# A change to a kernel

A Trainium2 kernel in raw Bass. Each change is traced through the code before it is run; then its result is given, and at the end why.

## The inputs

From the reference program:

~~~python
D_MODEL = 1024
BATCH = 1
SEQ = 512
DEPTH = 1
DEC_BATCH = 8
DEC_SEQ = 8
PAST_LEN = 1024
PAGE_SIZE = 128
GLA_HEADS = 4
GLA_DK = 64
GLA_DV = 128
GLA_GATE_RANK = 16
GLA_TAU = 16.0
GLA_CHUNK = 64
NSA_HEADS = 8
NSA_KV_HEADS = 2
NSA_GROUP = NSA_HEADS // NSA_KV_HEADS
NSA_HD = 64
CMP_LEN = 32
CMP_STRIDE = 16
SEL_BLOCK = 64
N_SEL = 8
WINDOW = 512
NSA_QBLOCK = 128
N_EXPERTS = 32
TOP_K = 4
D_EXPERT = 1024
SWIGLU_LIMIT = 7.0
SWIGLU_ALPHA = 1.702
MOE_BLOCK = 128
RMS_EPS = 1e-6
NEG_INF = -1e30
FORCE_SCORE = 1e4
GLA_QK_WIDTH = GLA_HEADS * GLA_DK
GLA_WIDTH = GLA_HEADS * GLA_DV
NSA_WIDTH = NSA_HEADS * NSA_HD
NSA_KV_WIDTH = 2 * NSA_KV_HEADS * NSA_HD
IN_SPLITS = (GLA_QK_WIDTH, GLA_QK_WIDTH, GLA_WIDTH, GLA_WIDTH, GLA_GATE_RANK,
             NSA_WIDTH, NSA_KV_WIDTH, NSA_KV_WIDTH, NSA_KV_WIDTH, 3 * NSA_HEADS)
D_IN = sum(IN_SPLITS)
MIX_WIDTH = GLA_WIDTH + NSA_WIDTH
kernel_name = "hymba_gla_nsa_moe_adaln_step"
~~~

The reference program's inputs, by name, type and shape:

~~~text
x_prompt: float32 [1, 512, 1024]
x_sample: float32 [8, 8, 1024]
c_prompt: float32 [1, 1024]
c_sample: float32 [8, 1024]
cache_cmp: float32 [1, 80, 128, 2, 2, 64]
cache_sel: float32 [1, 80, 128, 2, 2, 64]
state_win: float32 [1, 8, 512, 2, 2, 64]
state_gla: float32 [1, 8, 4, 64, 128]
page_table: int32 [8, 8]
w_ada: float32 [1, 1024, 6144]
b_ada: float32 [1, 6144]
g_mix: float32 [1, 1024]
g_ffn: float32 [1, 1024]
w_in: float32 [1, 1024, 2856]
w_a2: float32 [1, 16, 256]
b_a: float32 [1, 256]
g_gla: float32 [1, 128]
phi_pe: float32 [1, 2, 32, 64]
phi_w: float32 [1, 2, 2048, 64]
w_out: float32 [1, 1024, 1024]
w_router: float32 [1, 1024, 32]
b_router: float32 [1, 32]
w_gate: float32 [1, 32, 1024, 1024]
b_gate: float32 [1, 32, 1024]
w_up: float32 [1, 32, 1024, 1024]
b_up: float32 [1, 32, 1024]
w_down: float32 [1, 32, 1024, 1024]
b_down: float32 [1, 32, 1024]
g_final: float32 [1024]
~~~

## The kernel

This version passes the check below. Parts that the changes do not touch are left out, as marked.

~~~python
from contextlib import ExitStack
import numpy as np
import concourse.bass as bass
from concourse import mybir
F32 = mybir.dt.float32
F32R = mybir.dt.float32r
BF16 = mybir.dt.bfloat16
I32 = mybir.dt.int32
U32 = mybir.dt.uint32
ALU = mybir.AluOpType
ACT = mybir.ActivationFunctionType
AX = mybir.AxisListType
# ... lines 13 to 15 left out
SEQ = 512
NSEQ, TS = 8, 8
NTOK = SEQ + NSEQ * TS
TILES = [(t * P, P) for t in range(SEQ // P)] + [(SEQ, NSEQ * TS)]
# ... lines 20 to 23 left out
KVH, GRP, HD = 2, 4, 64
NE, TOPK, DE = 32, 4, 1024
BLK = 128
NSLOT = (NTOK * TOPK + NE * (BLK - 1)) // BLK
# ... lines 28 to 30 left out
ARENA = 53200
# ... lines 32 to 37 left out
DIN = C_NG + 3 * KVH * GRP
# ... lines 39 to 44 left out
def constants():
    p = np.arange(P)[:, None]
    cols, parts, at = {}, [], 0
# ... lines 48 to 56 left out
    tok = np.arange(NSEQ * TS)[None, :]
# ... lines 58 to 67 left out
    put("gla_s", ((p // TS == tok // TS) & (p <= tok)).astype(np.float32))
    b2, t8 = p // 64, p % TS
    put("same_q", ((p // 32 == c // 32) & (p % TS == c % TS)).astype(np.float32))
    put("new_keys", np.concatenate([np.where((tok // TS == 2 * i + b2) & (tok % TS <= t8), 0, NEG)
                                    for i in range(NSEQ // 2)], 1))
    put("win_old", np.where(np.arange(TS)[None, :] > t8, 0, NEG))
    blk = np.arange(NCMP_P)[None, :]
    put("cmp_p", np.concatenate([np.where(blk * GAPS + 2 * GAPS - 1 <= t * P + p, 0, NEG)
                                 for t in range(SEQ // P) for _ in range(KVH)], 1))
    put("seq_of", (p // TS == np.arange(NSEQ)[None, :]).astype(np.float32))
    n_b = at - n_a
    pos = np.arange(NTOK)[None, :]
    put("scan", np.broadcast_to(np.where(pos < SEQ, pos % CHUNK != 0, pos % TS != 0), (P, NTOK)).astype(np.float32))
    return cols, np.ascontiguousarray(np.concatenate(parts, 1), np.float32), n_a, n_b
CONST_COLS, CONST_ARRAY, N_CONST_A, N_CONST_B = constants()
class Core:
    def __init__(self, nc, ctx, io):
        self.nc, self.ctx, self.io = nc, ctx, io
        self.arena_at = (nc.sbuf_base + 31) // 32 * 32
        self.arena = ctx.enter_context(nc.sbuf_tensor("arena", [P, ARENA], F32))
# ... lines 88 to 90 left out
    def sem(self, name, carry=False):
        s = self.nc.alloc_semaphore(name=name)
        (self.carried if carry else self.sems).append(s)
        return s
# ... lines 95 to 100 left out
    def take(self, words):
        at = self.top
        self.top += (words + 7) // 8 * 8
        return self.arena[:, at:at + words]
    def const(self, name):
        at, n = CONST_COLS[name]
        return self.consts[:, at:at + n]
class Stack:
    def __init__(self, core, at, end, tensor=None):
        self.tensor, self.at, self.end = core.arena if tensor is None else tensor, at, end
    def take(self, words):
        at = self.at
        self.at += (words + 7) // 8 * 8
        assert self.at <= self.end, (self.at, self.end)
        return self.tensor[:, at:at + words]
def linker(engine, sem, count=None):
# ... lines 117 to 125 left out
def project(core):
# ... lines 127 to 129 left out
    own = Stack(core, core.z0, ARENA)
# ... lines 131 to 134 left out
    early = [core.arena[:, own.at + i * 4 * D:own.at + (i + 1) * 4 * D].rearrange("p (k n) -> p k n", k=2) for i in range(4)]
    own.take(2 * CH)
    hTh, hTl = (core.named(name, own.at + i * KT * NTOK, KT * NTOK).rearrange("p (k n) -> p k n", k=KT)
                for i, name in enumerate(("hT_high", "hT_low")))
    own.take(2 * KT * NTOK)
    hS = core.named("sample_rows", own.at, KT * (NTOK - SEQ)).rearrange("p (k n) -> p k n", k=KT)
# ... lines 141 to 148 left out
    hT = core.named("hT_full", core.pf + 3 * D, KT * NTOK).rearrange("p (k n) -> p k n", k=KT)
    low0 = [core.named(f"first_low{i}", core.pf + at, 4 * CW).rearrange("p (k n) -> p k n", k=4)
            for i, at in enumerate((ST * DIN - 4 * CW, NT * DIN - 4 * CW))]
    late = [core.arena[:, i * 2 * D:(i + 1) * 2 * D] for i in range(2)]
# ... lines 153 to 182 left out
    core.s_const = s_const
    core.mod_d = nc.dram_tensor("modulation", [9, 6 * D], F32).ap()
    core.s_modout = core.sem("mod_out", carry=True)
    def loads_of(c):
        return c // 3 + (0 if c % 3 == 0 else 1)
    with nc.Block() as block:
# ... lines 189 to 287 left out
        def _(dve):
# ... lines 289 to 323 left out
            for n in range(4):
                rows = slice(64 * (n % 2), 64 * (n % 2) + 64)
# ... lines 326 to 334 left out
            def full(kt):
                s = hT[:, kt, SEQ:NTOK].rearrange("p (b t) -> p b t", t=TS)
                dve.tensor_scalar(hT[:, kt, 0:SEQ], hT[:, kt, 0:SEQ], scaleT[:, kt, 0:1], shiftT[:, kt, 0:1], ALU.mult, ALU.add)
                link(dve.tensor_tensor(s, s, bcast(scaleT[:, kt, 1:9], 2, TS), ALU.mult))
                dve.tensor_tensor(hS[:, kt, :].rearrange("p (b t) -> p b t", t=TS), s, bcast(shiftT[:, kt, 1:9], 2, TS), ALU.add
# ... lines 340 to 356 left out
            for i in range(STEPS):
                c, t = divmod(i, ST)
                if i == STEPS - 1:
                    dve.wait_ge(s_mod, 2)
                    for b in (1, 2):
                        for j in range(4):
                            rows = slice(32 * j, 32 * j + 9)
# ... lines 364 to 373 left out
        def _(pe):
# ... lines 375 to 416 left out
            for kt in range(KT):
                for h in range(2):
                    rows = slice(64 * h, 64 * h + 64)
# ... lines 420 to 473 left out
QN, KSF, KWF, GQF, GKF, GAF, NF = 0, 4, 5, 6, 8, 10, 11
def gla(core):
    nc, io, ps = core.nc, core.io, core.psum
    proj, feat, mix = core.proj, core.feat, core.mix
    ident = core.const("ident")
    own = Stack(core, core.z0, core.z1 - 2 * DV - NSEQ * 2 * DV)
    CH = SEQ // CHUNK
    scan = own.take(NTOK)
    e1, e2, cum, qd, kinv, kend = (own.take(2 * NTOK).rearrange("p (j n) -> p j n", j=2) for _ in range(6))
# ... lines 483 to 489 left out
    top = Stack(core, own.end, core.z1)
# ... lines 491 to 498 left out
    s_out = core.s_state_out = core.sem("state_out", carry=True)
    s_zero, s_ga, s_gac = (core.sem(n) for n in ("gla_zeroed", "gate_rank_ps", "gate_rank_copied"))
# ... lines 501 to 508 left out
    core.s_kvout = core.sem("kv_stored", carry=True)
    core.n_kvout = 0
    def queries(bank, t0, n, h, e):
        q = ps[64 * e:64 * e + 64, bank, :].rearrange("p (i n) -> p i n", i=4)
        return feat[64 * h:64 * h + 64, QN + e:QN + GRP:2, t0:t0 + n], q[:, 2 * h:2 * h + 2, 0:n]
# ... lines 514 to 534 left out
    half = [slice(0, 64), slice(64, 128)]
    with nc.Block() as block:
        @block.sync
        def _(sp):
# ... lines 539 to 548 left out
            for h in range(KVH):
                rows = slice(64 * h, 64 * h + 64)
# ... lines 551 to 562 left out
            for b in range(NSEQ):
                sp.dma_start(io["out_8"][0, b, SEQ - TS:SEQ].rearrange("t c h d -> t (c h d)"),
                             proj[TS * b:TS * b + TS, ST, C_KW:C_KW + 256]).then_inc(core.s_kvout, 16)
            sp.dma_start(io["out_8"][0, :, 0:SEQ - TS].rearrange("b t c h d -> b (t c h d)"),
                         io["state_win"][0, :, TS:SEQ].rearrange("b t c h d -> b (t c h d)")).then_inc(core.s_kvout, 16)
# ... lines 568 to 577 left out
        def _(pool):
            pool.memset(att, 0.0).then_inc(s_zero, 1)
            pool.memset(qdb, 0.0).then_inc(s_zero, 1)
            pool.wait_ge(s_zero, 2)
            pool.memset(proj[64:P, ST, C_GV:C_GV + 512], 0.0).then_inc(s_zero, 1)
            pool.wait_ge(core.s_pageno, 16)
            pool.wait_ge(s_zero, 3)
            pool.memset(r4, 1.0).then_inc(s_zero, 1)
# ... lines 586 to 588 left out
        def _(pe):
# ... lines 590 to 615 left out
            for j in range(2):
                w = wa2[0:GRANK, j * P:(j + 1) * P]
                pe.matmul(ps[:, 6 + j, :], w, feat[0:GRANK, GAF, 0:SEQ], start=True, stop=True).then_inc(s_z, 1)
                pe.matmul(ps[:, 5, j * 64:j * 64 + 64], w, feat[0:GRANK, GAF, SEQ:NTOK],
# ... lines 620 to 646 left out
            def outputs(t):
                pe.wait_ge(s_s, 2 * t + 1)
                for j in range(2):
                    for e in range(2):
                        for i, r in enumerate(half):
                            pe.matmul(out_at(t, e)[r, j, :], att[:, e, t, j, r], v_of(t, slice(0, P), 2 * j + e),
# ... lines 653 to 679 left out
            rows = slice(0, NSEQ * TS)
            for j in range(2):
                for e in range(2):
                    pe.matmul(out_at(ST, e)[:, j, :], att[:, e, ST, j, 0:NSEQ * TS], v_of(ST, slice(0, P), 2 * j + e),
# ... lines 684 to 692 left out
            for b in range(NSEQ):
# ... lines 694 to 697 left out
                for j in range(2):
                    for e in range(2):
                        last = pe.matmul(update_b_at(b)[half[e], j, :], kb[0:NSEQ * TS, b, j * P + 64 * e:j * P + 64 * e + 64],
# ... lines 701 to 707 left out
        def _(act):
            link = linker(act, s_act)
            def move_queries(t):
                t0, n = TILES[t]
                act.wait_ge(s_ft, 2 * t + 1)
                for h in range(KVH):
# ... lines 714 to 731 left out
            act.activation(dec[:, :, 8:16], cum[:, :, SEQ + TS - 1:NTOK:TS], ACT.Exp, scale=g16).then_inc(s_e, 1)
# ... lines 733 to 754 left out
        def _(dve):
            link = linker(dve, s_dve)
            def move_rest(t):
                t0, n = TILES[t]
                dve.wait_ge(s_ft, 2 * t + 2)
                dve.tensor_copy(feat[:, 4:8, t0:t0 + n],
                                ps[:, 2 * (t % 2) + 1, :].rearrange("p (i n) -> p i n", i=4)[:, :, 0:n]).then_inc(s_fd, 1)
            def move_keys(t0, n, count):
                bank = KEYS[t0][0]
                dve.wait_ge(s_fc, count)
                if n == 2:
                    dst = feat[:, GKF:GKF + 2, t0 * P:(t0 + 2) * P].rearrange("p j (t n) -> p t j n", t=2)
                    dve.tensor_copy(dst, ps[:, bank, :].rearrange("p (t j n) -> p t j n", t=2, j=2)).then_inc(s_fcd, 1)
                else:
                    dve.tensor_copy(feat[:, GKF:GKF + 2, SEQ:NTOK], keys_at(ST)[:, :, 0:64]).then_inc(s_fcd, 1)
            dve.wait_ge(s_ga, ST)
            dve.tensor_copy(feat[0:GRANK, GAF, 0:SEQ], ps[0:GRANK, 6, :]).then_inc(s_gac, 1)
            dve.wait_ge(s_ga, NT)
            dve.tensor_copy(feat[0:GRANK, GAF, SEQ:NTOK], ps[0:GRANK, 7, 0:64]).then_inc(s_gac, 1)
# ... lines 774 to 778 left out
            for j in range(2):
                dve.tensor_scalar(e2[:, j, SEQ:NTOK], ps[:, 5, j * 64:j * 64 + 64], ba[:, j:j + 1], None, ALU.add).then_inc(s_zc, 1)
# ... lines 781 to 791 left out
            for a, b, c in ((0, SEQ, CHUNK), (SEQ, NTOK, TS)):
# ... lines 793 to 804 left out
            dve.tensor_tensor(kend, kend, feat[:, GKF:GKF + 2, :], ALU.mult).then_inc(s_kend, 1)
            dve.wait_ge(s_e1, 1)
            dve.scalar_tensor_tensor(qd, feat[:, GQF:GQF + 2, :], DK ** -0.5, e1, ALU.mult, ALU.mult).then_inc(s_qd, 1)
            dve.wait_ge(s_e, 1)
            dve.tensor_tensor(kinv, feat[:, GKF:GKF + 2, :], e2, ALU.mult).then_inc(s_kinv, 1)
            dve.wait_ge(s_zero, 3)
            dve.wait_ge(s_qd, 1)
            for j in range(2):
                diag = qdb[:, j].rearrange("p b (c n) -> p (b c) n", n=TS)[:, 0::NSEQ + 1, :]
                last = dve.tensor_copy(diag, qd[:, j, SEQ:NTOK].rearrange("p (b n) -> p b n", n=TS))
# ... lines 815 to 864 left out
            dve.wait_ge(s_zero, 4)
# ... lines 866 to 878 left out
def page_buffers(core):
    own = Stack(core, 0, core.z_consts)
    core.phi = own.take(2 * GAPS * P).rearrange("p (c l n) -> p c l n", c=2, l=GAPS)
    early = own.take(SLOTS // 2 * 512).rearrange("p (u n) -> p u n", u=SLOTS // 2)
    core.pages = [early[:, i, :] for i in range(SLOTS // 2)]
    core.pe_in = own.take(P)
    core.page_no = own.take(64).bitcast(I32)
    core.r4 = own.take(2 * GH * NT).rearrange("p (a t h) -> p a t h", a=2, t=NT)
    core.s_phi, core.s_pageno = (core.sem(n, carry=True) for n in ("phi_in", "page_numbers_in"))
    core.s_page = [[core.sem(f"page_in{i}_{u}", carry=True) for u in range(2)] for i in range(SLOTS)]
# ... lines 889 to 895 left out
def compress(core):
    nc, io, ps = core.nc, core.io, core.psum
    proj, ident = core.proj, core.const("ident")
    own = Stack(core, core.z0, core.z1)
    NB = NCMP_S
    core.kc = own.take((NSEQ + 1) * NB).rearrange("p (s n) -> p s n", n=NB)
    core.vc = own.take((NSEQ + 1) * P).rearrange("p (s n) -> p s n", n=P)
    kc, vc = core.kc, core.vc
    core.z_att = own.at
    phi, pe_in = core.phi, core.pe_in
    late = own.take(SLOTS // 2 * 512).rearrange("p (u n) -> p u n", u=SLOTS // 2)
    core.pages = pages = core.pages + [late[:, i, :] for i in range(SLOTS // 2)]
# ... lines 908 to 945 left out
    with nc.Block() as block:
# ... lines 947 to 963 left out
        def _(pe):
# ... lines 965 to 987 left out
            def accumulate(half, upto):
                pe.wait_ge(s_tra, (upto + 1) // 2)
                pe.wait_ge(s_trd, upto // 2)
                for c in range(2):
                    for l in range(GAPS):
                        for h in range(KVH):
                            if half == 1 and l == 0:
                                pe.wait_ge(s_whole, 2 * c + h + 1)
                            rows = slice(64 * h, 64 * h + 64)
# ... lines 997 to 1009 left out
        def _(act):
            def copy(o, s):
                return act.activation(o, s, ACT.Copy)
            def move_half(half):
                n = subs(half)
                for g in range(4):
# ... lines 1016 to 1019 left out
                    to, of = slice(64 * h, 64 * h + 64), slice(64 * (1 - h), 64 * (1 - h) + 64)
# ... lines 1021 to 1051 left out
        def _(dve):
            def add_halves(half):
                n = subs(half)
                for g in range(4):
                    c, h = divmod(g, 2)
                    dve.wait_ge(s_part, 4 * half + g + 1)
                    rows = slice(64 * h, 64 * h + 64)
# ... lines 1059 to 1087 left out
def past_buffers(core):
    core.z_past = core.z1 - 4 * PAST // PAGE * 256 - 64
    top = Stack(core, core.z_past, core.z1)
    core.table = top.take(64).bitcast(I32)
    core.sel = top.take(4 * PAST // PAGE * 256).rearrange("p (u k n) -> p u k n", u=4, k=PAST // PAGE)
    core.win = core.proj[:, 0:ST, 0:SEQ // P * 256].rearrange("p u (k n) -> p u k n", k=SEQ // P)
    core.s_table = core.sem("table2_in", carry=True)
    more = core.feat.rearrange("p i n -> p (i n)")[:, GQF * NTOK:GQF * NTOK + 2 * SEQ // P * 256]
    core.more_win = more.rearrange("p (u k n) -> p u k n", u=2, k=SEQ // P)
    core.s_sel = [core.sem(f"sel_in{i}", carry=True) for i in range(HELD)]
    core.s_win = [core.sem(f"old_win_in{i}", carry=True) for i in range(HELD)]
# ... lines 1099 to 1109 left out
def load_past(core, eng, b, pages):
    cache = core.io["cache_sel"].rearrange("a n t c h d -> (a n) t (c h d)")
    old_win = core.io["state_win"].rearrange("a b (k p) c h d -> (a b) p k (c h d)", p=P)
    for k, page in enumerate(pages):
        eng.dma_start(past_page(core, b, k), cache[bass.ds(page, 1), :, :].rearrange("n t c -> (n t) c")
                      ).then_inc(core.s_sel[b % HELD], 16)
    eng.dma_start(past_window(core, b), old_win[b]).then_inc(core.s_win[b % HELD], 16)
def prompt_attention(core):
    nc, io, ps = core.nc, core.io, core.psum
    proj, feat, mix, ident, kc, vc = core.proj, core.feat, core.mix, core.const("ident"), core.kc, core.vc
    past_buffers(core)
    own = Stack(core, core.z_att, core.z_past)
    core.gates = own.take(NT * 24).rearrange("p (t n) -> p t n", t=NT)
    core.identb = own.take(P // 2).bitcast(BF16)
# ... lines 1124 to 1129 stand in the diff
    pc = own.take(2 * KVH * NCMP_P).rearrange("p (u h n) -> p u h n", u=2, h=KVH)
    pT = own.take(2 * KVH * SEQ).rearrange("p (b h n) -> p b h n", b=2, h=KVH)
    pTc = own.take(KVH * P).rearrange("p (h n) -> p h n", h=KVH)
    oT = own.take(3 * P).rearrange("p (b n) -> p b n", b=3)
    mx = own.take(2 * 6).rearrange("p (u n) -> p u n", u=2)
    su = own.take(2 * 6).rearrange("p (u n) -> p u n", u=2)
    co = own.take(2 * 6).rearrange("p (u n) -> p u n", u=2)
    tmp = own.take(6 * HD).rearrange("p (b n) -> p b n", b=6)
    NU = (SEQ // P) * GRP
    SC = HD ** -0.5
    NR = 5
    BACK, TURN, OUT, CMP = 4, 5, 7, 3 * P
    s_zero, s_prep, s_ge = core.sem("prompt_kzc_zeroed"), core.sem("prompt_prep"), core.sem("gates_exp")
    s_scc, s_sc = core.sem("prompt_cmp_scores"), [core.sem("prompt_sel_scores"), core.sem("prompt_win_scores")]
# ... lines 1144 to 1148 left out
    def keys_of(u):
        return (u // GRP + 1) * P
# ... lines 1151 to 1153 left out
            eng.wait_ge(s_pta, 2 * u + r // 2)
        else:
            eng.wait_ge(s_ptd, 3 * u + (0, 1, 3).index(r) + 1)
    def move(eng, u, r, copy):
        k = NR * u + r
        eng.wait_ge(s_pt, k + 1)
        if r == 0:
            return copy(pTc[0:NCMP_P], ps[0:NCMP_P, TURN + k % 2, 0:KVH * P].rearrange("p (h n) -> p h n", h=KVH))
        b, h = divmod(r - 1, KVH)
        return copy(pT[:, b, h, 0:keys_of(u)], ps[:, TURN + k % 2, 0:keys_of(u)])
    with nc.Block() as block:
        @block.gpsimd
        def _(pool):
# ... lines 1167 to 1172 stand in the diff
        @block.sync
        def _(sp):
            sp.dma_start(core.table[0:1, 0:NSEQ * PAST // PAGE],
                         core.io["page_table"].rearrange("b n -> (b n)").unsqueeze(0)).then_inc(core.s_table, 16)
            sp.wait_ge(core.s_table, 16)
            for b in range(0, HELD, 2):
                load_past(core, sp, b, past_numbers(core, sp, b))
        @block.scalar
        def _(act):
            def copy(o, s):
                return act.activation(o, s, ACT.Copy)
            act.activation(gates[:, 0:ST, :], proj[:, 0:ST, C_NG:C_NG + 24], ACT.Exp, scale=-1.0)
            act.activation(gates[0:64, ST, :], proj[0:64, ST, C_NG:C_NG + 24], ACT.Exp, scale=-1.0).then_inc(s_ge, 1)
            def exp_cmp(u):
                act.wait_ge(s_mc, u + 1)
                for h in range(KVH):
# ... lines 1189 to 1191 left out
            def exps(u, b):
                nk = keys_of(u)
                act.wait_ge(s_m[b], u + 1)
                for h in range(KVH):
# ... lines 1196 to 1216 left out
        def _(dve):
            link = linker(dve, s_dve)
            dve.wait_ge(s_zero, 2)
            for h in range(KVH):
                rows = slice(64 * h, 64 * h + 64)
                dve.tensor_copy(kzc[rows, h * NCMP_P:(h + 1) * NCMP_P], kc[rows, NSEQ, 0:NCMP_P])
            dve.tensor_copy(identb, ident)
            at = 0
            for name in ("causal", "new_keys", "win_old", "cmp_p"):
                m = core.const(name)
                dve.tensor_copy(maskb[:, at:at + m.shape[1]], m)
                at += m.shape[1]
            for h in range(2):
                here, there = slice(64 * h, 64 * h + 64), slice(64 * (1 - h), 64 * (1 - h) + 64)
# ... lines 1231 to 1236 stand in the diff
                m = mx[:, u % 2, 0:2]
                dve.wait_ge(s_scc, u + 1)
                if u >= 2:
                    dve.wait_ge(s_pc, u - 1)
                link(dve.tensor_reduce(m, ps[:, BACK, CMP:CMP + KVH * NCMP_P].rearrange("p (h n) -> p h n", h=KVH), AX.X, ALU.max))
                negated(m).then_inc(s_mc, 1)
            def maxima(u, b):
                m = mx[:, u % 2, 2 + 2 * b:4 + 2 * b]
                dve.wait_ge(s_sc[b], u + 1)
                if u >= 2:
                    dve.wait_ge(s_p[b], u - 1)
                link(dve.tensor_reduce(m, ps[:, 2 * b:2 * b + 2, 0:keys_of(u)], AX.X, ALU.max))
                negated(m).then_inc(s_m[b], 1)
            def factors(u):
                t, g = divmod(u, GRP)
# ... lines 1252 to 1256 left out
                gv = gates[:, t, :].rearrange("p (h g b) -> p b h g", h=KVH, g=GRP)[:, :, :, g]
                cv = c.rearrange("p (b h) -> p b h", h=KVH)
                link(dve.tensor_tensor(cv, cv, gv, ALU.mult))
            def finish(u):
                t, g = divmod(u, GRP)
# ... lines 1262 to 1265 left out
                dst = mix[:, t, 512:1024].rearrange("p (h g d) -> p g h d", h=KVH, g=GRP)[:, g]
# ... lines 1267 to 1288 left out
        def _(pe):
            cmp_at = P + 256 + 8
            def query(u, rows=slice(0, P)):
                t, g = divmod(u, GRP)
                return feat[rows, QN + g, t * P:(t + 1) * P]
            def score_cmp(u):
                t = u // GRP
# ... lines 1296 to 1299 left out
                out = ps[:, BACK, CMP:CMP + KVH * NCMP_P]
# ... lines 1301 to 1303 left out
            def scores(u, b):
# ... lines 1305 to 1307 left out
                half = [slice(0, 64), slice(64, 128)]
                for h in range(KVH):
                    pe.matmul(ps[:, 2 * b + h, 0:nk], query(u, half[h]), feat[half[h], (KSF, KWF)[b], 0:nk],
                              start=True, stop=False)
                for i in range(2):
                    for h in range(KVH):
# ... lines 1314 to 1317 left out
            def to_key_major(u, r):
# ... lines 1319 to 1321 left out
                if r == 0:
                    pe.wait_ge(s_pc, u + 1)
                    for h in range(KVH):
                        last = pe.transpose(ps[0:NCMP_P, TURN + k % 2, h * P:(h + 1) * P], pc[:, u % 2, h, :], ident)
                else:
                    b, h = divmod(r - 1, KVH)
                    pe.wait_ge(s_p[b], u + 1)
                    for kb in range(u // GRP + 1):
# ... lines 1330 to 1332 left out
            def values(u):
                if u >= 1:
                    pe.wait_ge(s_oc, u)
                nb = u // GRP + 1
                moved(pe, NR * u)
                for h in range(KVH):
                    pe.matmul(ps[64 * h:64 * h + 64, OUT, 0:P], vc[0:NCMP_P, NSEQ, h * HD:(h + 1) * HD], pTc[0:NCMP_P, h, :],
                              start=True, stop=True)
                for b in range(2):
# ... lines 1342 to 1344 left out
                    for kb in range(nb):
                        for h in range(KVH):
# ... lines 1347 to 1375 left out
def output_buffers(core):
    row = core.pf + 2 * D
    places = [row, row + DIN, row + 2 * DIN] + [row + 3 * DIN + 512 * i for i in range(KT - 3)]
    wout0 = [core.arena[:, at:at + 512] for at in places]
    y0 = [core.arena[:, core.z1 + NT * D + 512 * t:core.z1 + NT * D + 512 * (t + 1)] for t in range(ST)]
    at = core.z1 - 2 * PAST // PAGE * 256
    wout1 = core.arena[:, at:core.z1].rearrange("p (k n) -> p k n", k=KT)
    return wout0, wout1, y0
def sample_attention(core):
    nc, io, ps = core.nc, core.io, core.psum
    proj, feat, mix, ident, kc, vc = core.proj, core.feat, core.mix, core.const("ident"), core.kc, core.vc
    gates, identb, maskb = core.gates, core.identb, core.maskb
    own = Stack(core, core.z_samp, core.z1 - 4 * PAST // PAGE * 256 - 64)
    low = Stack(core, 0, core.z_consts)
    s_vin, s_win = core.s_sel, core.s_win
    NP, R = PAST // PAGE, NSEQ * TS
# ... lines 1392 to 1398 stand in the diff
    ss = [low.take(NKS) for _ in range(2)]
    ws = [low.take(NKW) for _ in range(2)]
    fresh = own.take(NU * 2 * R).rearrange("p (i b n) -> p i b n", i=NU, b=2)
    pc = own.take(NU * 64).rearrange("p (i n) -> p i n", i=NU)
    pT = own.take(16 * P).rearrange("p (k n) -> p k n", k=16)
    im, sc, sc2, bm = (own.take(NU * 16).rearrange("p (i n) -> p i n", i=NU) for _ in range(4))
    v8 = own.take(NU * 8).rearrange("p (i n) -> p i n", i=NU)
    mxc, suc, coc = (own.take(NU) for _ in range(3))
    mx, su, co = (own.take(NU * 2).rearrange("p (i b) -> p i b", b=2) for _ in range(3))
    res = feat[:, GAF, 0:2 * P].rearrange("p (u n) -> p u n", u=2)
    core.nsa_d = nsa_d = nc.dram_tensor("nsa_rows", [KVH, GRP, NSEQ, TS, HD], F32).ap()
    gate_d = nc.dram_tensor("gate_rows", [R, 24], F32).ap()
    A, W, O, F, T0 = 0, 2, 3, 4, 5
    CMP, IMP = 0, 3 * P
    core.wout0, core.wout1, core.y0 = output_buffers(core)
    wout0, wout1, y0 = core.wout0, core.wout1, core.y0
    core.s_right = [core.sem(f"w_out_right_in{a}", carry=True) for a in range(2)]
    LEFT = KT // 2
    rounds = [("k", 0, r) for r in range(6)] + [("k", 1, r) for r in range(6)]
    for i in range(NU):
        rounds += [("p", i, r) for r in range(4)]
        if i + 2 < NU:
# ... lines 1421 to 1427 stand in the diff
    s_sc, s_wc, s_taken = core.sem("scores_ps"), core.sem("win_copied"), core.sem("scores_masked")
    s_ms, s_mw, s_es, s_ew = (core.sem(n) for n in ("sel_max", "win_max", "sel_exp", "win_exp"))
    s_pv, s_res = (core.sem(n) for n in ("pv_ps", "res_ready"))
    core.s_rout = s_rout = [core.sem(f"res_out{u}", carry=True) for u in range(2)]
    s_wo, s_turned, s_kept, s_yp, s_y = (core.sem(n) for n in (
        "w_out_left_in", "mix_turned_ps", "mix_turned", "y_left_ps", "y_left"))
    s_dve = core.sem("dve_p5")
    def evacuate(eng, n, copy):
        kind, i, r = rounds[n]
        src = ps[:, T0 + n % 3, :]
        eng.wait_ge(s_tr, n + 1)
        if kind == "p":
            rows = 64 if r == 2 else P
# ... lines 1441 to 1448 left out
    with nc.Block() as block:
        @block.sync
        def _(sp):
            sp.dma_start(gate_d, gates[0:R, ST, :]).then_inc(s_gd, 16)
# ... lines 1453 to 1455 left out
            sp.wait_ge(s_gd, 16)
            for b in range(NSEQ):
                sp.dma_start(grow[64 * (b % 2):64 * (b % 2) + 64, b // 2, :],
                             gate_d[TS * b:TS * b + TS, :].rearrange("t (q b) -> q t b", b=3)).then_inc(s_gr, 16)
            for b in range(HELD, NSEQ, 2):
                pages = past_numbers(core, sp, b)
                sp.wait_ge(s_pv, (b - HELD) // 2 + 1)
                load_past(core, sp, b, pages)
            for i in range(NU):
                if i == 1:
                    sp.wait_ge(s_pv, 2)
                    for a, sem in enumerate(core.s_right):
                        ks = slice(a * KT // 2, (a + 1) * KT // 2)
                        sp.dma_start(wout1[:, ks, :], w_out[:, ks, 512:1024]).then_inc(sem, 16)
                sp.wait_ge(s_res, i + 1)
                for s in range(2):
                    for h in range(KVH):
                        sp.dma_start(nsa_d[h, :, 2 * i + s, :, :],
                                     res[64 * s + 32 * h:64 * s + 32 * h + 32, i % 2, h * HD:(h + 1) * HD]
# ... lines 1475 to 1481 stand in the diff
                if b < NSEQ:
                    pages = past_numbers(core, pool, b)
                    pool.wait_ge(s_pv, i + 1)
                    load_past(core, pool, b, pages)
        @block.scalar
        def _(act):
            def copy(o, s):
                return act.activation(o, s, ACT.Copy)
            def turn(kind, i):
                for r in range(6 if kind == "k" else 4):
                    n = number[(kind, i, r)]
                    if by_act(n):
                        evacuate(act, n, copy).then_inc(s_ea, 1)
            def window(i):
                act.wait_ge(s_sc, i + 1)
                if i >= 2:
                    act.wait_ge(s_tr, number[("p", i - 2, 3)] + 1)
                copy(ws[i % 2][:, 0:SEQ], ps[:, W, :]).then_inc(s_wc, 1)
            def exps(i):
                act.wait_ge(s_mw, i + 1)
                w, s = ws[i % 2], ss[i % 2]
                act.activation(w, w, ACT.Exp, scale=SC, bias=mx[:, i, 1:2], accum_out=su[:, i, 1:2]).then_inc(s_ew, 1)
                act.wait_ge(s_ms, i + 1)
                act.activation(s, s, ACT.Exp, scale=SC, bias=mx[:, i, 0:1], accum_out=su[:, i, 0:1]).then_inc(s_es, 1)
# ... lines 1506 to 1512 stand in the diff
            last.then_inc(s_ec, 1)
            def keep_turned(g):
                t, a = divmod(g, 2)
                act.wait_ge(s_turned, g + 1)
                copy(mix[:, t, 512 * a:512 * (a + 1)], ps[:, F, :]).then_inc(s_kept, 1)
            def keep_left(t):
                act.wait_ge(s_yp, t + 1)
                copy(y0[t], ps[:, F, :]).then_inc(s_y, 1)
            turn("k", 0)
            keep_turned(0)
            window(0)
            keep_turned(1)
            turn("k", 1)
# ... lines 1526 to 1549 left out
        def _(dve):
# ... lines 1551 to 1557 left out
                return dve.tensor_scalar(m, m, -SC, BIG, ALU.mult, ALU.min)
            def masked(i):
                s, w = ss[i % 2], ws[i % 2]
                dve.wait_ge(s_sc, i + 1)
                if i >= 2:
                    dve.wait_ge(s_tr, number[("p", i - 2, 3)] + 1)
                dve.tensor_copy(s[:, PAST:NKS], fresh[:, i, 0, :])
                link(dve.tensor_copy(w[:, SEQ:NKW], fresh[:, i, 1, :]))
                dve.wait_ge(s_wc, i + 1)
                link(dve.tensor_reduce(mx[:, i, 1:2], w, AX.X, ALU.max))
                negated(mx[:, i, 1:2]).then_inc(s_mw, 1)
                dve.tensor_tensor(s[:, 0:PAST].rearrange("p (k n) -> p k n", k=NBLK_S),
                                  ps[:, A:A + 2, :].rearrange("p a n -> p (a n)").rearrange("p (k n) -> p k n", k=NBLK_S),
                                  bcast(bm[:, i, :], 2, 64), ALU.add).then_inc(s_taken, 1)
# ... lines 1572 to 1584 stand in the diff
            turn("k", 0)
            dve.wait_ge(s_ec, 1)
            link(dve.tensor_scalar(coc, suc, 1e-30, None, ALU.max))
            link(dve.reciprocal(coc, coc))
            link(dve.tensor_tensor(pc[:, :, 0:NCMP_S], pc[:, :, 0:NCMP_S], bcast(coc, 2, NCMP_S), ALU.mult))
            link(dve.tensor_reduce(im, pc.rearrange("p i (j n) -> p i j n", n=4), AX.X, ALU.add))
            dve.tensor_tensor(im[:, :, 1:16], im[:, :, 1:16], pc[:, :, 3:63:4], ALU.add).then_inc(s_im, 1)
            turn("k", 1)
            dve.wait_ge(s_imp, 1)
            link(dve.tensor_copy(sc, ps[:, O, IMP:IMP + NU * 16].rearrange("p (i n) -> p i n", i=NU)))
            link(dve.memset(sc[:, :, 0:16:15], -1.0))
            for i in range(NU):
                last = dve.max(v8[:, i, :], sc[:, i, :])
            link(last)
# ... lines 1599 to 1607 left out
            for i in range(NU):
# ... lines 1609 to 1618 left out
                dve.wait_ge(s_gr, 16 * NSEQ)
# ... lines 1620 to 1630 left out
        def _(pe):
# ... lines 1632 to 1638 left out
            def rows(i, s, bank, a, b, rhs, start, stop):
                return pe.matmul(ps[64 * s:64 * s + 64, bank, a:b], qs[:, 2 * i + s, :], rhs, start=start, stop=stop)
# ... lines 1641 to 1654 left out
            def scores(i):
# ... lines 1656 to 1661 left out
                pe.matmul(ps[:, W, 0:TS], identb, maskb[:, P + 256:P + 256 + TS], start=False, stop=True)
# ... lines 1663 to 1683 left out
            def values(i):
                evacuated(number[("p", i, 3)])
                if i > 0:
                    pe.wait_ge(s_res, i)
                def group(br, terms):
                    for k, (w, v) in enumerate(terms):
                        for s in range(2):
                            c = slice(64 * s, 64 * s + 64)
                            last = pe.matmul(ps[c, O, br * P:(br + 1) * P], w[:, c], v[s], start=(k == 0),
                                             stop=(k == len(terms) - 1))
                    return last
                two = range(2)
                group(0, [(pT[0:NCMP_S, 10], [vc[0:NCMP_S, 2 * i + s, :] for s in two])])
                group(1, [(pT[:, k], [past_page(core, 2 * i + s, k)[:, P:256] for s in two]) for k in range(NP)]
# ... lines 1698 to 1704 stand in the diff
            last.then_inc(s_cs, 1)
            for i in range(NU):
                for b, slot in enumerate((KSF, KWF)):
                    a = (2 * i + b) * R
                    for s in range(2):
                        rows(i, s, F, a, a + R, feat[:, slot, SEQ:NTOK], True, False)
                    last = pe.matmul(ps[:, F, a:a + R], identb, maskb[:, P + 64 * i:P + 64 * i + R], start=False, stop=True)
            last.then_inc(s_fs, 1)
            def turn_mix(g):
                t, a = divmod(g, 2)
                if g == 0:
                    pe.wait_ge(s_fc, 1)
                else:
# ... lines 1718 to 1767 left out
def routing_tables(core):
    words = 3 * 512
    own = Stack(core, 0, words, core.named("routing", core.z_consts - words, words))
    core.xg = own.take(D)
    core.row_of, core.weight_of = own.take(NSLOT).bitcast(I32), own.take(NSLOT)
    core.tokens, core.none = own.take(1).bitcast(I32), own.take(1).bitcast(I32)
    core.blocks = own.take(NSLOT + 5).bitcast(I32)
    core.eye, core.unit = own.take(P), own.take(1)
    core.s_xg = core.sem("rows_gathered", carry=True)
# ... lines 1777 to 1793 left out
def gather_rows(core, pool):
    pool.indirect_dma_start(core.xg, None, core.h2_d, bass.IndirectOffsetOnAxis(ap=core.tokens.bitcast(U32), axis=0),
                            bounds_check=NTOK - 1, oob_is_err=False).then_inc(core.s_xg, 16)
def output_and_router(core):
# ... lines 1798 to 1800 left out
    own = Stack(core, core.pf, core.z1)
    core.gate2 = own.take(2 * D).rearrange("p (w n) -> p w n", w=2)
    core.z_moe = own.at
    own.take(KT * NTOK + KT * D)
    hole = [core.pf + 2 * D + i * DIN + 512 for i in range(3)]
    wout0, wout1, y0 = core.wout0, core.wout1, core.y0
    mixST = mix[:, ST, 0:KT * (NTOK - SEQ)].rearrange("p (k n) -> p k n", k=KT)
    gate2 = core.gate2
    core.w, core.mats, core.s_w = expert_weights(core)
    late = Stack(core, core.z_late, ARENA - N_SPLIT)
    core.at_row = at_row = late.take(NT * TOPK * P).rearrange("p (t j r) -> p t j r", t=NT, j=TOPK)
    core.at_over = at_over = late.take(NT * TOPK * 2 * OVER).rearrange("p (t j w k) -> p t j w k", t=NT, j=TOPK, w=2)
    core.tabf = late.take(NSLOT)
    core.oh = oh = late.take(NT * TOPK * NE).rearrange("p (t j e) -> p t j e", t=NT, j=TOPK)
    core.starts = late.take(NT * TOPK * NE).rearrange("p (t j e) -> p t j e", t=NT, j=TOPK)
    core.wn, core.over, core.one4, core.first, core.oidx = (
        late.take(NT * TOPK).rearrange("p (t j) -> p t j", t=NT) for _ in range(5))
    core.ostart, core.token, core.slots = late.take(NE), late.take(NT), late.take(OVER)
    wn, over, ostart = core.wn, core.over, core.ostart
    own.end = core.z_late
# ... lines 1821 to 1824 left out
    own = Stack(core, late.at, core.z1 - 2 * PAST // PAGE * 256)
    ex_out = [core.arena[:, hole[0] + 512:hole[0] + 512 + D], own.take(D)]
    ex_ffn = [core.arena[:, at:at + 2 * D].rearrange("p (v n) -> p v n", v=2) for at in hole[1:3]]
# ... lines 1828 to 1847 left out
    b32 = core.arena[:, hole[0]:hole[0] + 2 * BQ]
# ... lines 1849 to 1851 left out
    expwT = core.named("expert_weights_turned", upper.at, NTOK)[:, 0:NTOK]
    upper.take(NTOK)
# ... lines 1854 to 1857 left out
    core.h2_d = nc.dram_tensor("h2_rows", [NTOK, D], F32).ap()
    core.ffn_d = nc.dram_tensor("ffn_rows", [NTOK, D], F32).ap()
    core.bias_d = nc.dram_tensor("bias_parts", [NE, D // BQ, 3, 2, BQ], BF16).ap()
# ... lines 1861 to 1877 left out
    core.s_begun = core.sem("begin_out", carry=True)
    with nc.Block() as block:
        @block.sync
        def _(sp):
# ... lines 1882 to 1884 left out
            sp.dma_start(mix[0:NSEQ * TS, ST, 512:1024].rearrange("p (q d) -> p q d", d=HD),
# ... lines 1886 to 1898 left out
            for s in range(NSEQ):
                rows = slice(TS * s, TS * s + TS)
                sp.dma_start(ex_out[1][rows, :], core.mod_d[1 + s:2 + s, 2 * D:3 * D].to_broadcast([TS, D])).then_inc(s_exps, 16)
                sp.dma_start(ex_ffn[1][rows].rearrange("p v n -> p (v n)"),
                             core.mod_d[1 + s:2 + s, 3 * D:5 * D].to_broadcast([TS, 2 * D])).then_inc(s_exps, 16)
            for t, (t0, n) in enumerate(TILES):
# ... lines 1905 to 1911 left out
                if t == 1:
                    sp.dma_start(gate2[:, 0, :], core.mod_d[0:1, 5 * D:6 * D].to_broadcast([P, D])).then_inc(s_gate2, 16)
                    for s in range(NSEQ):
                        sp.dma_start(gate2[TS * s:TS * s + TS, 1, :], core.mod_d[1 + s:2 + s, 5 * D:6 * D].to_broadcast([TS, D])
# ... lines 1916 to 2061 left out
        def _(act):
            link = linker(act, s_act)
            act.wait_ge(s_mt, 1)
            act.activation(mixST[:, 0:4, :], ps[:, 0, 0:4 * (NTOK - SEQ)].rearrange("p (k n) -> p k n", k=4), ACT.Copy
# ... lines 2066 to 2120 left out
            copy_shares(SEQ, NTOK - SEQ, ps[0:THREE, 2, 0:NTOK - SEQ], 2)
# ... lines 2122 to 2124 left out
        def _(dve):
            link = linker(dve, s_dve)
            link(dve.memset(ones, 1.0))
            dve.tensor_copy(beforeb, core.const("before"))
            dve.tensor_copy(onesb, bcast(core.const("one")[:, 0], 1, P)).then_inc(s_wb, 1)
            dve.tensor_copy(ek[:, 0:NE], core.const("iota_e"))
            dve.tensor_copy(core.eye, ident)
            dve.tensor_copy(core.unit, core.const("one"))
# ... lines 2133 to 2143 left out
            dve.tensor_copy(mixST[:, 4:8, :], ps[:, 1, 0:4 * (NTOK - SEQ)].rearrange("p (k n) -> p k n", k=4)).then_inc(s_mtd, 1)
# ... lines 2145 to 2173 left out
            def place(t):
# ... lines 2175 to 2178 left out
                for b in range(2, -(-NTOK // BLK)):
# ... lines 2180 to 2187 left out
            def split_shares(t0, n, src, count):
                low = slice(NE, 2 * NE)
                dve.wait_ge(s_expwa, count)
                dve.tensor_tensor(expwT[low, t0:t0 + n].bitcast(F32R), src, expwT[low, t0:t0 + n], ALU.subtract).then_inc(s_expwd, 1)
            for t, (t0, n) in enumerate(TILES):
# ... lines 2193 to 2225 left out
                if t == 3:
                    dve.wait_ge(s_bs, 1)
                    low = slice(2 * NE, THREE)
# ... lines 2229 to 2236 left out
            split_shares(SEQ, NTOK - SEQ, ps[NE:2 * NE, 2, 0:NTOK - SEQ], 2)
# ... lines 2238 to 2242 left out
            for b in range(2, -(-NTOK // BLK)):
# ... lines 2244 to 2246 left out
            one = slice(0, 1)
# ... lines 2248 to 2260 left out
def expert_weights(core):
    words = ARENA - N_SPLIT - core.z_moe
    core.moe = Stack(core, 0, words, core.named("expert_buffers", core.z_moe, words))
    w = core.moe.take(LANDING * QK * D).rearrange("p (s k n) -> p s k n", s=LANDING, k=QK)
    core.moe.end = LANDING * QK * D + 5 * D
    core.z_late = core.z_moe + core.moe.end
    mats = [core.io[n].rearrange("a e (p k) n -> (a e) p k n", k=KT) for n in ("w_gate", "w_up", "w_down")]
    return w, mats, [core.sem(f"w_in{i}", carry=True) for i in range(LANDING)]
# ... lines 2269 to 2273 left out
def experts(core):
# ... lines 2275 to 2281 left out
    at = [core.z_moe + core.moe.at]
# ... lines 2283 to 2287 left out
    ident, one = core.eye, core.unit
# ... lines 2289 to 2310 left out
    gfin, hot, junk, yg = xg, g[:, 0:NTOK], s, u
# ... lines 2312 to 2333 left out
    with nc.Block() as block:
# ... lines 2335 to 2385 left out
        def _(pool):
# ... lines 2387 to 2403 left out
            def add_rows(n, done):
# ... lines 2405 to 2407 left out
                pool.indirect_dma_start(core.ffn_d, bass.IndirectOffsetOnAxis(ap=row_out.bitcast(U32), axis=0), y, None,
                                        bounds_check=NTOK - 1, oob_is_err=False, compute_op=ALU.add).then_inc(s_yo, 16)
# ... lines 2410 to 2710 left out
KV = (2, KVH, HD)
OUTPUTS = [(1, SEQ, D), (NSEQ, TS, D), (1, 1, SEQ) + KV, (1, 1, SEQ) + KV, (1, 1, SEQ) + KV, (1, 1, GH, DK, DV),
           (1, NSEQ, TS) + KV, (1, NSEQ, TS) + KV, (1, NSEQ, SEQ) + KV, (1, NSEQ, GH, DK, DV)]
ZONE = ARENA - 22464 - NT * D - NF * NTOK
def build(nc, io, stages=None):
    with ExitStack() as ctx:
        core = Core(nc, ctx, io)
        core.x = core.take(NT * D).rearrange("p (t d) -> p t d", t=NT)
        core.mod = core.take(3 * 512).rearrange("p (b n) -> p b n", b=3)
        core.z_consts = core.top
        core.consts = core.take(N_CONST_A + N_CONST_B)
        core.pf = core.top
        core.proj_flat = core.take(NT * DIN)
        core.proj = core.proj_flat.rearrange("p (t n) -> p t n", t=NT)
        core.z0, core.z1 = core.top, core.top + ZONE
        mixed = Stack(core, core.z1, ARENA)
        core.mix = mixed.take(NT * D).rearrange("p (t d) -> p t d", t=NT)
        core.feat = mixed.take(NF * NTOK).rearrange("p (i n) -> p i n", i=NF)
# ... lines 2729 to 2747 left out
~~~

## The check

Each version is built for the chip and then run in the instruction-level simulator with its race detector on. The run must end, and the outputs must be finite and agree with the reference within bounds. A version can fail by a data race, a semaphore race, a deadlock, NaN or inf, wrong values, a read of memory that it has not written, or a refusal by the build. The simulator fills memory that was never written with NaN and refuses most reads of bytes that still belong to an earlier tile. The race detector takes semaphore waits and drains, with what follows from them, as order. Queue order serves between TensorE's matmuls and transposes, except in the row-tile case below; on another engine it does not order a compute instruction's write after an earlier compute instruction's read, whatever the distance. It also counts as data races, when nothing orders them, two engines on one PSUM bank and 32-partition quadrant, reads included; two matmuls from different row tiles of one tiling mode into one bank and quadrant; and two Pool instructions in which different Q7 cores both read or both write the same 16 partitions, the cores being counted from each operand's start partition. A wait on an engine's compute instruction covers its earlier compute instructions. Most reads of SBUF or PSUM bytes last written under another tensor's name are refused, padding included.

## Change 1, to the kernel above

~~~diff
--- before.py
+++ after.py
@@ -1124,6 +1124,10 @@
     core.maskb = own.take((P + 256 + 8 + 8 * NCMP_P) // 2).bitcast(BF16)
     core.z_samp = own.at
     gates, identb, maskb = core.gates, core.identb, core.maskb
+    core.qs = qs = core.arena[:, core.z_past - NSEQ * 64:core.z_past].rearrange("p (b n) -> p b n", b=NSEQ)
+    own.end -= NSEQ * 64
+    core.s_q = core.sem("qs_ready", carry=True)
+    s_qz = core.sem("qs_zeroed")
     identx, causalx = own.take(P // 2).bitcast(BF16), own.take(P // 2).bitcast(BF16)
     kzc = own.take(KVH * NCMP_P)
     pp = own.take(2 * 2 * KVH * SEQ).rearrange("p (u b h n) -> p u b h n", u=2, b=2, h=KVH)
@@ -1167,6 +1171,8 @@
             for h in range(KVH):
                 rows = slice(64 * (1 - h), 64 * (1 - h) + 64)
                 pool.memset(kzc[rows, h * NCMP_P:(h + 1) * NCMP_P], 0.0).then_inc(s_zero, 1)
+            pool.wait_ge(s_zero, 2)
+            pool.memset(qs, 0.0).then_inc(s_qz, 1)
             pool.wait_ge(core.s_table, 16)
             for b in range(1, HELD, 2):
                 load_past(core, pool, b, past_numbers(core, pool, b))
@@ -1231,6 +1237,13 @@
                 dve.tensor_copy(identx[here], ident[there])
                 last = dve.tensor_copy(causalx[here], core.const("causal")[there])
             last.then_inc(s_prep, 1)
+            dve.wait_ge(s_qz, 1)
+            for h in range(KVH):
+                rows = slice(64 * h, 64 * h + 64)
+                for g in range(GRP):
+                    last = dve.tensor_copy(qs[rows, :, 32 * h + 8 * g:32 * h + 8 * g + 8],
+                                           feat[rows, QN + g, SEQ:NTOK].rearrange("p (b t) -> p b t", t=TS))
+            last.then_inc(core.s_q, 1)
             def negated(m):
                 return dve.tensor_scalar(m, m, -SC, BIG, ALU.mult, ALU.min)
             def max_cmp(u):
@@ -1392,7 +1405,8 @@
     NWT = SEQ // P
     NKS, NKW = PAST + R, SEQ + R
     NU, SC = NSEQ // 2, HD ** -0.5
-    qs = own.take(NSEQ * 64).rearrange("p (b n) -> p b n", b=NSEQ)
+    qs = core.qs
+    own.end -= NSEQ * 64
     grow = own.take(NU * 3).rearrange("p (i b) -> p i b", b=3)
     kTs = [stack.take(2 * PAST).rearrange("p (s n) -> p s n", s=2) for stack in (own, low)]
     kTw = [stack.take(2 * SEQ).rearrange("p (s n) -> p s n", s=2) for stack in (own, low)]
@@ -1421,7 +1435,7 @@
             rounds += [("k", i + 2, r) for r in range(6)]
     LATE = HELD // 2
     number = {x: n for n, x in enumerate(rounds)}
-    s_zero, s_q, s_gd, s_gr = (core.sem(n) for n in ("qs_zeroed", "qs_ready", "gates_out", "gate_rows_in"))
+    s_zero, s_gd, s_gr = (core.sem(n) for n in ("pc_zeroed", "gates_out", "gate_rows_in"))
     s_tr, s_ea, s_ed = core.sem("tr_ps"), core.sem("tr_by_act"), core.sem("tr_by_dve")
     s_cs, s_mc, s_ec, s_fs, s_fc = (core.sem(n) for n in ("cmp_scores", "cmp_max", "cmp_exp", "fresh_scores", "fresh_copied"))
     s_im, s_imp = core.sem("imp_rows"), core.sem("imp_ps")
@@ -1475,7 +1489,6 @@
                                      ).then_inc(s_rout[i % 2], 16)
         @block.gpsimd
         def _(pool):
-            pool.memset(qs, 0.0).then_inc(s_zero, 1)
             pool.memset(pc, 0.0).then_inc(s_zero, 1)
             for i in range(NU):
                 b = 2 * i + HELD + 1
@@ -1506,7 +1519,7 @@
             act.wait_ge(s_fs, 1)
             copy(fresh, ps[:, F, :].rearrange("p (i b n) -> p i b n", i=NU, b=2)).then_inc(s_fc, 1)
             act.wait_ge(s_mc, 1)
-            act.wait_ge(s_zero, 2)
+            act.wait_ge(s_zero, 1)
             for i in range(NU):
                 last = act.activation(pc[:, i, 0:NCMP_S], ps[:, O, CMP + i * NCMP_S:CMP + (i + 1) * NCMP_S], ACT.Exp, scale=SC,
                                       bias=mxc[:, i:i + 1], accum_out=suc[:, i:i + 1])
@@ -1572,13 +1585,6 @@
                 dve.wait_ge(s_taken, i + 1)
                 link(dve.tensor_reduce(mx[:, i, 0:1], s, AX.X, ALU.max))
                 negated(mx[:, i, 0:1]).then_inc(s_ms, 1)
-            dve.wait_ge(s_zero, 2)
-            for h in range(KVH):
-                rows = slice(64 * h, 64 * h + 64)
-                for g in range(GRP):
-                    last = dve.tensor_copy(qs[rows, :, 32 * h + 8 * g:32 * h + 8 * g + 8],
-                                           feat[rows, QN + g, SEQ:NTOK].rearrange("p (b t) -> p b t", t=TS))
-            last.then_inc(s_q, 1)
             dve.wait_ge(s_cs, 1)
             link(dve.tensor_reduce(mxc, ps[:, O, CMP:CMP + NU * NCMP_S].rearrange("p (i n) -> p i n", i=NU), AX.X, ALU.max))
             negated(mxc).then_inc(s_mc, 1)
@@ -1698,7 +1704,7 @@
                       + [(pT[0:64, 8], [proj[0:64, ST, C_KS + P:C_KS + 256] for s in two])])
                 group(2, [(pT[:, 12 + k], [past_window(core, 2 * i + s)[:, k, P:256] for s in two]) for k in range(NWT)]
                       + [(pT[0:64, 9], [proj[0:64, ST, C_KW + P:C_KW + 256] for s in two])]).then_inc(s_pv, 1)
-            pe.wait_ge(s_q, 1)
+            pe.wait_ge(core.s_q, 1)
             for i in range(NU):
                 for s in range(2):
                     last = rows(i, s, O, CMP + i * NCMP_S, CMP + (i + 1) * NCMP_S, kc[:, 2 * i + s, :], True, True)
~~~

### Trace

1. Hunks in order.
   - Prompt buffers: `core.qs` becomes arena words `z_past-512 : z_past`, `own.end` drops 512, a carried semaphore `core.s_q` and a local `s_qz` are added.
   - Prompt Pool: a self-wait `s_zero>=2`, then a memset of `qs` that increments `s_qz`.
   - Prompt DVE: wait `s_qz`, eight copies from `feat` to `qs`, increment `core.s_q`.
   - Sample buffers: `qs` aliases `core.qs`, and `own.end` drops 512.
   - Sample semaphores: the local `s_q` goes, and `s_zero` is renamed `pc_zeroed`.
   - Sample Pool: the `qs` memset is removed.
   - Sample ACT: the wait on `s_zero` goes from 2 to 1.
   - Sample DVE: the wait and the copies are removed.
   - Sample PE: waits `core.s_q`.

2. Geometry. ZONE = 53200-22464-5120-11*576 = 19280 words. `z_past` = z1-8192-64 = z0+11024, so `qs` is z0+10512 to z0+11024. `core.table` begins at z_past and `sel` follows it, so neither touches `qs`.

3. Does the prompt stack reach into `qs`? The `own` stack starts at z_att = z0+568+1152 = z0+1720 (63 sample compressed blocks). Its takes, with 31 prompt blocks, are gates 120, identb 64, maskb 320, identx and causalx 128, kzc 64, pp 4096, pc 128, pT 2048, pTc 256, oT 384, mx/su/co 48, tmp 384. The sum is 8040, so the top is z0+9760. The end is z0+10512. It fits with 752 words (about 3 KB) to spare, and in bytes per partition 39040 <= 42048.

4. Does the sample stack reach into it? z_samp = z0+1720+504 = z0+2224. The takes are grow 16, kTs 2048, kTw 1024, fresh 512, pc 256, pT 2048, four of 64 = 256, v8 32, and six of 8 = 48. That is 6240, with top z0+8464 against z0+10512. The other buffers slide down by 512 words onto prompt scratch (`identx`, `causalx`, `kzc`, `pp`), which no sample line reads, and the prompt block has ended by then. `gates`, `identb` and `maskb` lie below z_samp and stay put.

5. Could something else own z0+10512..11024 between the prompt write and the last sample read? The printed prefetches are `sel` at z_past+64 and up, `win` in `proj`, and `more_win` in `feat` from GQF*576 for 2048 words. `wout1` starts at z1-4096 and `wout0` is in `proj`. `y0` lies in `feat` words 0 to 2047. `low` holds 2048+1024+2*1088+2*576 = 6400 words below z_consts. None meets `qs`. The body of `past_page` is left out; the printed buffers show no place in this range.

6. Could a DMA still be reading the region when the Pool memset runs early in the prompt? The carried outputs of `gla` are the states, in the top 2304 words (z0+16976 on), and the keys, in `proj`. Compress takes pages from z_att upwards, and those are consumed there. The printed lines leave no carried reader of this range.

7. Pool order. The kzc memsets are on rows 64:128 (h=0), then 0:64 (h=1). Counted from each operand's start partition, core 0 writes partitions 64-79 in the first, while for the full 128-row `qs` memset core 4 writes them. The Trainium skill's GPSIMD reference says consecutive Pool instructions are no barrier between the Q7 cores. `pool.wait_ge(s_zero, 2)` stands before the memset. Exactly two increments exist, both from earlier Pool memsets, so this closes the conflict and cannot hang.

8. Prompt DVE against Pool. `dve.wait_ge(s_qz, 1)` follows `last.then_inc(s_prep, 1)`, and `s_qz` has one increment, 0 to 1. First copy, h=0, g=0: rows 0:64, columns 0:8 of each of 8 sequences, from `feat[0:64, 0, 512:576]` viewed as (8, 8). A middle one, h=0, g=3: columns 24:32. The last, h=1, g=3: rows 64:128, columns 56:64 from slot 3. All eight destinations are disjoint, so no pair on DVE needs a wait. Shapes are [64, 8, 8] on both sides, each with one SBUF input starting in the same quadrant as the output, and fp32 to fp32.

9. Are the `feat` bytes the same as in the sample phase? Query slots 0..3 are filled in `gla` by `move_queries`, and the ST tile gives columns 512:576. Prompt attention only reads them. `more_win` begins at slot 6, beyond KWF=5. The source is ready and unchanged. Moving the read earlier also takes it away from `keep_left`, which overwrites `feat` words 0..2047 with `y0` during the sample phase.

10. Does the added DVE wait form a cycle? Pool needs only its own two memsets before `s_qz`, and no DVE increment. PE needs `s_prep`, which DVE posts before the new wait. ACT waits on DVE later. No cycle.

11. `core.s_q` carried. It has one increment in the prompt phase, and the sample PE waits for 1. The wait on the last copy covers the earlier seven, per the check's rule. The local `s_qz` has been waited by DVE before its phase ends. The name "qs_ready" is used once. "qs_zeroed" moves to the prompt, and the sample one becomes "pc_zeroed", so no name is doubled. The clearing lines for carried semaphores are left out; `s_table` and `s_sel` take the same call.

12. Sample `s_zero`. The sole printed increment is `pool.memset(pc, 0.0).then_inc(s_zero, 1)`. ACT waits for 1 before its Exp into `pc[:, i, 0:63]`, so the write is ordered after the memset. A leftover wait for 2 would hang; both printed ones (ACT, DVE) are altered or removed.

13. The removed DVE wait also ordered DVE after the `pc` memset. DVE reads column 63 in `tensor_reduce(im, pc...)`, which only the memset writes. Chain: the memset posts s_zero, ACT waits 1 and posts `s_ec`, and DVE does `wait_ge(s_ec, 1)` before touching `pc`. The order still follows.

14. Other things that hung on the old copies: PE's first bank-O write waited for DVE through `s_q`. DVE reads no PSUM in that stretch, and the first reduce of bank O comes after `s_cs`. Nothing is lost. PE then reads `qs[:, 2i+s, :]`: i=0 takes sequences 0 and 1, i=3 takes 6 and 7, all 64 columns. The off-diagonal halves (rows 0:64, columns 32:64 and the reverse) are zero from the memset, written under the arena's name and read under it.

15. Weighing. The riskiest new access is the full-partition Pool memset of `qs` right after the half-partition ones. The `s_zero>=2` wait closes it, and `s_qz` closes the DVE overlay. Space holds in both phases, and the `pc` order survives through `s_ec`. What remains is unseen lines. The forecast is a pass.

Verdict before the run: it passes the check (chance of passing: 90 in 100).

### Result

The version passed the check.

## Why change 1 passed

A near version failed with a data race:

~~~text
RaceCondition: Serialization hazard (Pool instruction with Q7 core 0 writing SBUF partitions 64-79 then Pool instruction with Q7 core 4 writing SBUF partitions 64-79): the earlier instruction is Pool instruction #42 and engine Pool is only synchronized with Pool instructions through #41 when the current instruction issues; two Q7 cores both reading, or both writing, the same 16 SBUF partitions at the same time can corrupt data and hang the Pool engine (seen on trn2 hardware). Make the Pool engine wait for the earlier instruction's completion before it issues the current one.
Earlier instruction:
[cut]
~~~

From that version to this one:

~~~diff
--- before.py
+++ after.py
@@ -1172,4 +1172,5 @@
                 rows = slice(64 * (1 - h), 64 * (1 - h) + 64)
                 pool.memset(kzc[rows, h * NCMP_P:(h + 1) * NCMP_P], 0.0).then_inc(s_zero, 1)
+            pool.wait_ge(s_zero, 2)
             pool.memset(qs, 0.0).then_inc(s_qz, 1)
             pool.wait_ge(core.s_table, 16)
~~~

The easiest place to break is the prompt Pool block. `pool.memset(kzc[rows, ...], 0.0)` first covers rows 64:128. With Q7 cores counted from the operand's start partition, core 0 writes partitions 64-79. `pool.memset(qs, 0.0)` covers all 128 rows, so core 4 writes those same partitions.

The two memsets touch different columns, so no byte is shared, but the check's rule counts two Q7 cores writing the same 16 partitions. The Trainium skill's GPSIMD reference adds that consecutive Pool instructions are no barrier between the cores. Its warning is about stale reads; the two-writer rule comes from the check and the message.

The near version lacks only `pool.wait_ge(s_zero, 2)`. Its message names "Q7 core 0 writing SBUF partitions 64-79 then Pool instruction with Q7 core 4" on the same partitions. Pool instruction #42 is likely the rows 64:128 memset, and Pool was synchronized only through #41. The wait needs both kzc increments, so it orders that memset before the full one.

The relocation also holds. The prompt stack ends at z0+9760 and the sample stack at z0+8464, both below `qs` at z0+10512. `s_qz` orders the DVE copies after the memset, and `core.s_q` orders the sample PE reads.

On a chip. No chip run of this version is shown, and a pass in the simulator leaves that open.

The trace in hindsight. The forecast was right. Step 7 decided it: it derived core 0 against core 4 on partitions 64-79 and closed the pair with `pool.wait_ge(s_zero, 2)`, the pair the near version's message reports. The recount confirms 19280, z0+11024, 8040, 752, 6240 and 6400.



Step 3 took 63 and 31 compressed blocks from constants whose definitions are left out. Steps 5, 6 and 11 rested on left-out lines: the body of `past_page`, the DMAs still in flight, and the clearing of carried semaphores. The pass settles those doubts for the simulator. No second fault was named.

To carry over. When a Pool memset over all 128 partitions is placed after Pool memsets that start at partition 64, count the Q7 cores from each operand's start partition. Where two cores share 16 partitions, look for a Pool wait on the earlier memset's completion, even if the bytes are disjoint.
